# A change to a kernel

A Trainium2 kernel in raw Bass. Each change is traced through the code before it is run; then its result is given, and at the end why.

## The inputs

From the reference program:

~~~python
D_MODEL = 1024
BATCH = 1
SEQ = 1024
DEPTH = 1
CTX_LEN = 256
GRID_W = 64
NORM_EPS = 1e-6
ROPE_BASE = 10000.0
Q_BLOCK = 128
GDN_HEADS = 4
GDN_DK = 128
GDN_DV = 128
GDN_CHUNK = 64
CONV_W = 5
GDN_WIDTH = GDN_HEADS * GDN_DV
GDN_QK = GDN_HEADS * GDN_DK
GDN_CONV_CH = 2 * GDN_QK + GDN_WIDTH
GDN_COLS = GDN_CONV_CH + GDN_WIDTH + 4 * GDN_HEADS
MLA_HEADS = 4
MLA_Q_RANK = 256
MLA_KV_RANK = 128
MLA_NOPE = 64
MLA_ROPE = 32
MLA_V = 64
MLA_WIDTH = MLA_HEADS * MLA_V
MLA_COLS = MLA_Q_RANK + MLA_KV_RANK + MLA_ROPE + MLA_WIDTH
MLA_SCALE = (MLA_NOPE + MLA_ROPE) ** -0.5
DIFF_HEADS = 4
DIFF_QK = 32
DIFF_V = 64
DIFF_WIDTH = DIFF_HEADS * DIFF_V
DIFF_QK_COLS = DIFF_HEADS * 2 * DIFF_QK
DIFF_COLS = 2 * DIFF_QK_COLS + 2 * DIFF_WIDTH
DIFF_SCALE = DIFF_QK ** -0.5
MIX_WIDTH = GDN_WIDTH + MLA_WIDTH + DIFF_WIDTH
IN_COLS = GDN_COLS + MLA_COLS + DIFF_COLS
kernel_name = 'hybrid_parallel_groups_dit_block'
_drawn_inputs = setup_inputs
def setup_inputs(seed: int = 0) -> dict:
    key = jax.random.key(seed)
    ks = jax.random.split(key, 20)
    L = DEPTH
    def nrm(k, shape, s):
        return jax.random.normal(k, shape, jnp.float32) * s
    dt = jnp.exp(jax.random.uniform(ks[11], (L, 2, GDN_HEADS), jnp.float32,
                                    minval=math.log(1e-3), maxval=math.log(1e-1)))
    return {
        'x': nrm(ks[0], (BATCH, SEQ, D_MODEL), 1.0),
        'c': nrm(ks[1], (BATCH, D_MODEL), 1.0),
        'ctx': nrm(ks[2], (BATCH, CTX_LEN, D_MODEL), 1.0),
        'c_ctx': nrm(ks[3], (D_MODEL,), 1.0),
        'ada_w': nrm(ks[4], (L, D_MODEL, 3 * D_MODEL), 0.5 * D_MODEL ** -0.5),
        'ada_b': nrm(ks[5], (L, 3 * D_MODEL), 0.01),
        'pre_gain': 1.0 + nrm(ks[6], (L, D_MODEL), 0.02),
        'post_gain': 1.0 + nrm(ks[7], (L, D_MODEL), 0.02),
        'w_in': nrm(ks[8], (L, D_MODEL, IN_COLS), D_MODEL ** -0.5),
        'gdn_conv': nrm(ks[9], (L, CONV_W, GDN_CONV_CH), CONV_W ** -0.5),
        'gdn_a_log': jnp.log(jax.random.uniform(ks[10], (L, 2, GDN_HEADS), jnp.float32, minval=1.0, maxval=16.0)),
        'gdn_dt_bias': dt + jnp.log(-jnp.expm1(-dt)),
        'gdn_out_gain': 1.0 + nrm(ks[12], (L, GDN_DV), 0.02),
        'mla_q_gain': 1.0 + nrm(ks[13], (L, MLA_Q_RANK), 0.02),
        'mla_w_uq': nrm(ks[14], (L, MLA_Q_RANK, MLA_HEADS * (MLA_NOPE + MLA_ROPE)), MLA_Q_RANK ** -0.5),
        'mla_kv_gain': 1.0 + nrm(ks[15], (L, MLA_KV_RANK), 0.02),
        'mla_w_ukv': nrm(ks[16], (L, MLA_KV_RANK, MLA_HEADS * (MLA_NOPE + MLA_V)), MLA_KV_RANK ** -0.5),
        'diff_lambda': nrm(ks[17], (L, 4, DIFF_QK), 0.1),
        'diff_sub_gain': 1.0 + nrm(ks[18], (L, DIFF_V), 0.02),
        'w_out': nrm(ks[19], (L, MIX_WIDTH, D_MODEL), MIX_WIDTH ** -0.5),
    }
def setup_inputs(seed=0):
    import zlib
    import numpy as np
    out = dict(_drawn_inputs(seed))
    spreads = {}
    factors = {'ada_b': 4.635,
     'pre_gain': 6.936,
     'post_gain': 8.0,
     'gdn_out_gain': 8.0,
     'mla_q_gain': 8.0,
     'mla_w_uq': 3.785,
     'mla_kv_gain': 8.0,
     'diff_lambda': 8.0,
     'diff_sub_gain': 8.0}
    for name, (base, spread) in spreads.items():
        noise = np.random.default_rng([zlib.crc32(name.encode()), seed]).standard_normal(out[name].shape)
        drawn = base * np.exp(spread * noise) if base else spread * noise
        out[name] = __import__('jax').numpy.asarray(drawn.astype(out[name].dtype))
    for name, factor in factors.items():
        out[name] = (out[name] * factor).astype(out[name].dtype)
    return out
~~~

## The kernel

This version passes the check below. Parts that the changes do not touch are left out, as marked.

~~~python
import math
from contextlib import ExitStack
import numpy as np
import concourse.bass as bass
from concourse import mybir
F32 = mybir.dt.float32
ALU = mybir.AluOpType
ACT = mybir.ActivationFunctionType
AX = mybir.AxisListType
P = 128
D = 1024
KD = D // P
LAT, CTX = 1024, 256
TOK = LAT + CTX
NT = TOK // P
NLAT = LAT // P
SEG = 512
H = 4
# ... lines 19 to 24 left out
MLA_NOPE, MLA_ROPE, MLA_V = 64, 32, 64
MLA_QK = MLA_NOPE + MLA_ROPE
# ... lines 27 to 51 left out
def hybrid_block(nc, x, ctx_in, cols_d, const_d, rope_d, ada_w, w_in, w_uq, w_ukv, w_out, out):
    es = ExitStack()
    with es:
# ... lines 55 to 58 left out
        def need(eng, s, n):
            if n > 0:
                eng.wait_ge(s, n)
        ps = es.enter_context(nc.psum_tensor("ps", [P, 8, SEG], F32))
# ... lines 63 to 87 left out
        ident, ones = cst("ident"), cst("ones")
# ... lines 89 to 143 left out
        S = view(20, 2, H * P)
# ... lines 145 to 158 left out
        dk = view(98, 2, TOK)
# ... lines 160 to 167 left out
        QTm = view(0, H, LAT)
        KTm = view(16, H, TOK)
        V_tok = view(148, NT, H * MLA_V)
        cq_sq = view(118, 2, LAT)
        kv_sq = view(126, TOK)
        cq_rn = view(118, LAT)
        kv_rn = view(126, TOK)
        kr_buf = view(122, LAT)
        prob = view(118, 4, TOK)
        wT = view(138, 2, TOK)
        o_tok = view(158, 2, 2 * H * 64)
        d_sq = view(162, H, 64)
        dqz = [view(36, 2 * H, P), view(85, 2 * H, P)]
        NSET = NLAT * 3 * H
        stat = sb("stat", [P, 2 * NSET + 4 * NLAT * 2 * H + 2 * NLAT * H + 16])
        nmax = stat[:, 0:NSET]
# ... lines 184 to 205 left out
        n_sq n_exp n_done mq_mm mq_ev mq_swap mq_t mq_c mq_done mk_mm mk_ev mk_rope mv_mm mv_ev kr_c kr_done
        qz_done sc_mm mx_done p_exp l_inv w_done wt_mm wt_ev_a wt_ev_d pv_mm pv_ev d_sqd d_red d_ln d_exp d_norm ot_mm mix_b
        wo_in y_mm y_sq y_ln y_exp y_scaled x2_in0 x2_in1 y_out0 y_out1 y_added""".split()
        sm = {n: sem(n) for n in names}
# ... lines 210 to 219 left out
        def ntok(kind):
            return LAT if kind in LAT_ONLY else TOK
        def aux_jobs():
            jobs = []
            for i in range(NG + 3):
# ... lines 225 to 230 left out
                if 0 <= t < NG and GDN_TILES[t] == "misc":
                    jobs.append(("logits", t, 0, TOK, i))
                if 0 <= t < NG and GDN_TILES[t] in "kv":
                    for s, w in segments(TOK):
# ... lines 235 to 237 left out
        def aux_at(i, what):
            return [(j, a) for j, a in enumerate(AUX) if a[4] == i and a[0] in what]
# ... lines 240 to 248 left out
        for j in range(len(REST_TILES) + 1):
            if j >= 1:
                kind = REST_TILES[j - 1]
                if kind in ("za", "dq", "dk"):
                    for s, w in segments(LAT):
                        AUX2.append((kind, j - 1, s, w, j))
                if kind == "dv":
                    for s, w in segments(TOK):
                        AUX2.append((kind, j - 1, s, w, j))
                if j == NORM_AT:
                    AUX2 += [("sum_q", -1, s, w, j) for s, w in segments(LAT)]
                    AUX2 += [("sum_kv", -1, s, w, j) for s, w in segments(TOK)]
# ... lines 261 to 268 left out
        ROPED = [j for j, k in enumerate(REST_TILES) if k in ("dq", "dk")]
        ZT = [j for j, k in enumerate(REST_TILES) if k[0] == "z" or k == "dz"]
        CT = [j for j, k in enumerate(REST_TILES) if j not in ZT]
        order = [[8, 9] + list(range(8)), [9, 8] + list(range(7, -1, -1))]
        LATSTEP = [[m for m in range(20) if order[m % 2][m // 2] < NLAT]][0]
        UNITS = [(qb, u) for qb in range(NLAT) for i in range(H) for u in (i, H + i)]
        def sets_of(n):
            qb, u = UNITS[n]
# ... lines 277 to 282 stand in the diff
            sp.dma_start(cols[:, :], cols_d).then_inc(sm["cols_in"], 16)
            sp.dma_start(const[:, :, :], const_d).then_inc(sm["const_in"], 16)
            sp.dma_start(ada[0], ada_w[0]).then_inc(ada_in[0], 16)
            sp.dma_start(ada[1], ada_w[1]).then_inc(ada_in[1], 16)
            for gi, (t0, n) in enumerate(GROUPS):
                for t in range(t0, t0 + n):
                    sp.dma_start(xin[:, t, :], xv[t] if t < NLAT else cv_d[t - NLAT]).then_inc(x_in[gi], 16)
# ... lines 290 to 298 left out
            sp.dma_start(hT_spill, arena[:, 0:KD * TOK]).then_inc(sm["spill"], 16)
# ... lines 300 to 304 left out
            half = KD // 2 * TOK
# ... lines 306 to 320 left out
            sp.wait_ge(sm["mq_done"], H)
# ... lines 322 to 326 left out
            for t in range(NLAT):
                if t == 0:
                    sp.wait_ge(sm["wt_mm"], 3 * len(UNITS))
# ... lines 330 to 339 left out
        def wait_aux(pe, j):
            strict = "gates" in (AUX[j][0], AUX[j - 1][0], AUX[j - 2][0])
            need(pe, sm["aux_read"], j if strict else j - 1)
        def turn_x(pe, gi):
            t0, n = GROUPS[gi]
            for k in range(KD):
                q = gi * KD + k
# ... lines 347 to 351 left out
                for t in range(n):
                    last = nc.tensor.transpose(ps[:, 4 + q % 4, t * P:(t + 1) * P],
                                               xin[:, t0 + t, k * P:(k + 1) * P], ident)
                last.then_inc(sm["xT_mm"], 1)
        def project(pe, i, n, free_sem, free_n, done, parity=None, late_half=None):
            parity = i % 2 if parity is None else parity
            pe.wait_ge(w_in_s[i % W_RING], 16 * (i // W_RING + 1))
            if free_sem is not None:
                need(pe, free_sem, free_n)
            for s, w in segments(n):
                for k in range(KD):
                    if late_half is not None and s == 0 and k == KD // 2:
                        pe.wait_ge(late_half, 16)
                    last = nc.tensor.matmul(ps[:, 3 * parity + s // SEG, 0:w], w_ring[:, i % W_RING, k, :],
                                            hT[:, k, s:s + w], start=(k == 0), stop=(k == KD - 1))
            last.then_inc(done, 1)
        def swap_q(pe, h):
# ... lines 369 to 372 left out
            need(pe, sm["mq_t"], h)
            for s, w in segments(LAT):
                last = nc.tensor.matmul(ps[KR0:KR0 + 32, 6 + s // SEG, 0:w],
                                        cst("swap")[KR0:KR0 + 32, KR0:KR0 + 32],
                                        QTm[KR0:KR0 + 32, h, s:s + w], start=True, stop=True)
            last.then_inc(sm["mq_swap"], 1)
        @block.tensor
        def _(pe):
            mm, tr = nc.tensor.matmul, nc.tensor.transpose
            pe.wait_ge(sm["c_silu"], 1)
            def modulate(piece):
                pe.wait_ge(ada_in[piece], 16)
                need(pe, sm["row_read"], piece)
                b = 6 if piece == 2 else 0
                for k in range(KD):
                    for i in range(2):
                        last = mm(ps[64 * i:64 * i + 2, b + i, :], cs[:, 2 * k:2 * k + 2],
                                  ada[piece][:, k, i * SEG:(i + 1) * SEG], start=(k == 0), stop=(k == KD - 1))
# ... lines 391 to 503 left out
            for i in range(NT):
                for d in range(2):
# ... lines 506 to 510 left out
                    need(pe, sm["s_upd"], m - 1)
                    lat_before = len([q for q in LATSTEP if q <= m - 2])
                    need(pe, sm["o1_done"], lat_before)
                    for h in range(H):
                        last = mm(ps[:, 4 * d, h * P:(h + 1) * P], kT[:, h, cc], S[:, d, h * P:(h + 1) * P],
                                  start=True, stop=True)
                    last.then_inc(sm["ks_mm"], 1)
                    if c < NLAT:
                        need(pe, sm["t2_done"], lat_before)
                        for h in range(H):
                            last = mm(ps[:, 4 * d + 3, h * P:(h + 1) * P], qT[:, h, cc], S[:, d, h * P:(h + 1) * P],
                                      start=True, stop=True)
                        last.then_inc(sm["qs_mm"], 1)
                for d in range(2):
# ... lines 525 to 527 left out
                    for h in range(H):
                        last = mm(ps[:, 4 * d + 1, h * P:(h + 1) * P], Um[:, d, h * P:(h + 1) * P],
                                  R[:, d, h * P:(h + 1) * P], start=True, stop=True)
                    last.then_inc(sm["tr4_mm"], 1)
                for d in range(2):
# ... lines 533 to 535 left out
                    for h in range(H):
                        last = mm(ps[:, 4 * d + 2, h * P:(h + 1) * P], k_tok[:, c, h * P:(h + 1) * P],
                                  Vs[:, d, h * P:(h + 1) * P], start=True, stop=True)
                    last.then_inc(sm["ds_mm"], 1)
                    if c < NLAT:
                        for h in range(H):
                            last = mm(ps[:, 4 * d, h * P:(h + 1) * P], QK[:, d * NLAT + c, h * P:(h + 1) * P],
# ... lines 543 to 545 left out
            for j in range(NR + 1):
# ... lines 547 to 557 left out
                for a, (kind, t, s, w, jj) in enumerate(AUX2):
# ... lines 559 to 562 left out
                    if kind == "za":
                        pe.wait_ge(sm["o_ready"], 1)
                        h = t - first_of["za"]
                        for c in range(w // P):
                            cc = s // P + c
                            last = tr(ps[:, bank, c * P:(c + 1) * P], o_acc[:, cc, h * P:(h + 1) * P], ident)
                    elif kind == "sum_q":
                        pe.wait_ge(sm["n_sq"], 3)
                        for k in range(2):
                            last = mm(ps[:, bank, 0:w], ones, cq_sq[:, k, s:s + w], start=(k == 0), stop=(k == 1))
                    elif kind == "sum_kv":
                        last = mm(ps[:, bank, 0:w], ones, kv_sq[:, s:s + w], start=True, stop=True)
                    elif kind == "swap_kr":
                        pe.wait_ge(sm["kr_back"], 16)
                        last = mm(ps[KR0:KR0 + 32, bank, 0:w], cst("swap")[KR0:KR0 + 32, KR0:KR0 + 32],
                                  krT[KR0:KR0 + 32, s:s + w], start=True, stop=True)
                    else:
                        pe.wait_ge(sm["c_evac"], CT.index(t) + 1)
                        if kind == "dv":
                            for c in range(w // P):
                                last = tr(ps[:, bank, c * P:(c + 1) * P], dvT[:, s + c * P:s + (c + 1) * P], ident)
                        else:
                            src = (dq if kind == "dq" else dk)[:, t - first_of[kind], :]
                            last = mm(ps[:, bank, 0:w], cst("swap"), src[:, s:s + w], start=True, stop=True)
# ... lines 587 to 590 left out
            for h in range(H):
                b = 2 * (h % 2)
                need(pe, sm["mq_ev"], h - 1)
                for s, w in segments(LAT):
                    for k in range(2):
                        last = mm(ps[0:MLA_QK, b + s // SEG, 0:w], uq_sb[:, k, h * MLA_QK:(h + 1) * MLA_QK],
# ... lines 597 to 600 left out
            for v in range(NT // 2):
# ... lines 602 to 605 left out
                for e in range(2):
                    c = 2 * v + e
                    last = mm(ps[:, v % 2, 256 * e:256 * e + 256], ckv[:, c * P:(c + 1) * P],
                              ukv_sb.rearrange("p (h a) -> p h a", h=H)[:, :, MLA_NOPE:], start=True, stop=True)
                last.then_inc(sm["mv_mm"], 1)
            swap_q(pe, H - 1)
            for h in range(H):
                if h == 0:
                    pe.wait_ge(sm["mv_ev"], NT // 2)
                need(pe, sm["mk_ev"], h - 1)
                b = 3 * (h % 2)
                for s, w in segments(TOK):
# ... lines 618 to 645 stand in the diff
                s, w = KSEG[gi]
                if gi == 0:
                    if u < H:
                        pe.wait_ge(sm["p_exp"], sets_of(n)[0] + 1)
                    else:
                        pe.wait_ge(sm["w_done"], qb * H + u - H + 1)
# ... lines 652 to 698 stand in the diff
                    pe.wait_ge(sm["wo_in"], 16 * KD)
                    pe.wait_ge(sm["mix_b"], 2 * NLAT)
                    pe.wait_ge(sm["p_exp"], NSET)
                b = 2 * (t % 2)
                need(pe, sm["y_scaled"], t - 1)
                for i in range(2):
                    for k in range(KD):
                        last = mm(ps[:, b + i, :], mixT[:, k, t * P:(t + 1) * P], wo_sb[k][:, i * SEG:(i + 1) * SEG],
# ... lines 707 to 709 left out
        def _(act):
# ... lines 711 to 714 left out
            def x_stat(gi):
                t0, n = GROUPS[gi]
                act.wait_ge(x_in[gi], 16 * n)
                for t in range(t0, t0 + n):
                    need(act, sm["ssq_done"], t)
# ... lines 720 to 723 left out
                act.wait_ge(sm["rs_done"], 2 * gi + 1)
                A(r, r, ACT.Exp, scale=-0.5).then_inc(sm["rs_done"], 1)
            def rows_out(piece):
                act.wait_ge(sm["ada_mm"], piece + 1)
                need(act, sm["mod_turn"], piece)
                b = 6 if piece == 2 else 0
                A(mod_row[0:2, 0:SEG], ps[0:2, b, :], ACT.Copy)
                A(mod_row[64:66, SEG:D], ps[64:66, b + 1, :], ACT.Copy).then_inc(sm["row_read"], 1)
            rows_out(0)
            for gi, (t0, n) in enumerate(GROUPS):
                x_stat(gi)
                if gi == 0:
                    rows_out(1)
                for k in range(1, KD, 2):
                    q = gi * KD + k
# ... lines 739 to 744 left out
            def turned_out(i):
                for j, (what, t, s, w, _) in aux_at(i, ("turn", "logits")):
                    act.wait_ge(sm["aux_mm"], j + 1)
                    bank = 6 + j % 2
                    if what == "logits":
                        A(gates[:, 0:16 * NT], ps[:, bank, 0:16 * NT], ACT.Copy).then_inc(sm["aux_read"], 1)
# ... lines 751 to 753 left out
                    A(dst[:, s // P:(s + w) // P, h * P:(h + 1) * P],
                      ps[:, bank, 0:w].rearrange("p (c n) -> p c n", n=P), ACT.Copy,
# ... lines 756 to 769 left out
            for i in range(NG + 3):
# ... lines 771 to 774 left out
                if i < NG:
                    act.wait_ge(sm["in_mm"], i + 1)
                    b = 3 * (i % 2)
                    if i == 0:
                        A(misc[:, 0:LAT], ps[:, b:b + 2, :], ACT.Copy)
                        A(misc[:, LAT:TOK], ps[:, b + 2, 0:CTX], ACT.Copy).then_inc(sm["evac_done"], 1)
                    else:
                        if i < 3:
                            act.wait_ge(sm["pad_done"], 6)
                        need(act, sm["conv_step"], 5 * (i - 2))
                        op = A(raw[i % 2][:, 2:2 + LAT], ps[:, b:b + 2, :], ACT.Copy)
                        if GDN_TILES[i] != "q":
                            op = A(raw[i % 2][:, CTX_RAW:CTX_RAW + CTX], ps[:, b + 2, 0:CTX], ACT.Copy)
# ... lines 788 to 790 left out
                if i == 3:
                    act.wait_ge(sm["gp_mm"], 1)
                    A(GP[:, :], ps[:, 6:8, :], ACT.Copy).then_inc(sm["GP_done"], 1)
                t = i - 1
                if 1 <= t < NG:
                    n = LAT if GDN_TILES[t] == "q" else CV_W
                    act.wait_ge(sm["conv_step"], 5 * t)
                    need(act, sm["silu_done"], t - 1)
# ... lines 799 to 811 left out
            for g, group in enumerate(INVERSES):
                for s, c in enumerate(group):
# ... lines 814 to 822 left out
                    A(iv[s]["gbc"], g_[:, c, :].unsqueeze(2).broadcast_to([P, 8, P]), ACT.Copy
                      ).then_inc(sm["gbc_done"], 1)
                for s, c in enumerate(group):
                    act.wait_ge(sm["ex_done"], 8 * (c + 1))
                    A(iv[s]["E"], iv[s]["E"], ACT.Exp).then_inc(sm["e_done"], 1)
                for s, c in enumerate(group):
                    act.wait_ge(sm["tr_mm"], c + 1)
                    act.wait_ge(sm["qk_done"], 2 * min(c + 1, NLAT))
                    A(iv[s]["P"], ps[:, 2 * s, :], ACT.Copy).then_inc(sm["p_done"], 1)
            for m in LATSTEP:
# ... lines 833 to 835 left out
                need(act, sm["oa_done"], len([q for q in LATSTEP if q <= m - 2]))
                for h in range(H):
                    op = A(t2[:, d, h * P:(h + 1) * P], ps[:, 4 * d + 3, h * P:(h + 1) * P], ACT.Copy,
# ... lines 839 to 845 left out
            for j, kind in enumerate(REST_TILES):
# ... lines 847 to 849 left out
                if j in ZT:
                    z = ZT.index(j)
                    need(act, sm["z_done"], z - 1)
# ... lines 853 to 857 left out
                if kind == "dv":
                    need(act, sm["aux2_mm"], len([a for a in AUX2 if a[4] <= j]) if i else 0)
                dst = {"cq": lambda: cq[:, i, :], "ckv": lambda: ckv, "dq": lambda: dq[:, i, :],
                       "dk": lambda: dk[:, i, :], "dv": lambda: dvT}[kind]()
                op = A(dst[:, 0:LAT], ps[:, b:b + 2, :], ACT.Copy, scale=DIFF_SCALE if kind == "dq" else 1.0)
                if kind not in LAT_ONLY:
                    op = A(dst[:, LAT:TOK], ps[:, b + 2, 0:CTX], ACT.Copy)
                op.then_inc(sm["c_evac"], 1)
                if j == NORM_AT:
                    sums = [(a, e) for a, e in enumerate(AUX2) if by_act(e)]
# ... lines 868 to 877 left out
            for h in range(H):
                act.wait_ge(sm["mq_mm"], h + 1)
                b = 2 * (h % 2)
                A(QTm[0:MLA_QK, h, :], ps[0:MLA_QK, b:b + 2, :], ACT.Copy, scale=MLA_SCALE).then_inc(sm["mq_ev"], 1)
            for v in range(NT // 2):
                act.wait_ge(sm["mv_mm"], v + 1)
                A(V_tok[:, 2 * v:2 * v + 2, :], ps[:, v % 2, :].rearrange("p (a b) -> p a b", a=2),
                  ACT.Copy).then_inc(sm["mv_ev"], 1)
            for h in range(H):
                act.wait_ge(sm["mk_mm"], h + 1)
                b = 3 * (h % 2)
                A(KTm[0:MLA_NOPE, h, 0:LAT], ps[0:MLA_NOPE, b:b + 2, :], ACT.Copy)
                A(KTm[0:MLA_NOPE, h, LAT:TOK], ps[0:MLA_NOPE, b + 2, 0:CTX], ACT.Copy).then_inc(sm["mk_ev"], 1)
                if h == 0:
                    act.wait_ge(sm["kr_done"], 1)
                A(KTm[KR0:MLA_QK, h, :], krT[KR0:MLA_QK, :], ACT.Copy).then_inc(sm["mk_rope"], 1)
            def exps(st):
                act.wait_ge(sm["mx_done"], st + 1)
                if st >= 4:
                    prev = [q for q in range(len(UNITS)) if st - 4 in sets_of(q)][0]
                    act.wait_ge(sm["wt_mm"], 3 * (prev + 1))
                if st < 4:
                    act.wait_ge(sm["n_done"], 3)
                b = 3 * (st % 2)
                A(prob[:, st % 4, :], ps[:, b:b + 3, :].rearrange("p a b -> p (a b)")[:, 0:TOK], ACT.Exp,
                  bias=nmax[:, st:st + 1], accum_out=lsum[:, st:st + 1]).then_inc(sm["p_exp"], 1)
            def turned(n, gi):
                s, w = KSEG[gi]
# ... lines 906 to 912 stand in the diff
                  bias=eps_col).then_inc(sm["d_ln"], 1)
# ... lines 914 to 929 stand in the diff
                b = 2 * (t % 2)
                need(act, sm["y_sq"], t)
                A(y_junk, ps[:, b:b + 2, :], ACT.Square, accum_out=yst[:, t:t + 1]).then_inc(sm["y_sq"], 1)
                act.wait_ge(sm["y_sq"], t + 1)
                r = yst[:, NLAT + t:NLAT + t + 1]
                A(r, yst[:, t:t + 1], ACT.Ln, scale=1.0 / D, bias=eps_col).then_inc(sm["y_ln"], 1)
# ... lines 936 to 938 left out
        def _(dve):
# ... lines 940 to 950 left out
            def xn(gi):
                t0, n = GROUPS[gi]
                for t in range(t0, t0 + n):
                    dve.wait_ge(sm["rs_done"], 2 * gi + 2)
                    V.tensor_scalar(xin[:, t, :], xin[:, t, :], rstd[:, t:t + 1], None,
                                    ALU.mult).then_inc(sm["xn_done"], 1)
            def hT_even(gi):
                t0, n = GROUPS[gi]
                m = 0 if t0 < NLAT else 1
                for k in range(0, KD, 2):
                    q = gi * KD + k
# ... lines 962 to 989 left out
            def gate_row():
# ... lines 991 to 993 left out
                V.tensor_tensor(gp_diag, ident.unsqueeze(1).broadcast_to([P, KD, P]),
                                gp_col.unsqueeze(2).broadcast_to([P, KD, P]), ALU.mult).then_inc(sm["diag_done"], 1)
            def gates_d0():
                logits_read = [j for j, a in enumerate(AUX) if a[0] == "logits"][0] + 1
                dve.wait_ge(sm["aux_read"], logits_read)
                V.tensor_tensor(xa, lg[:, :, 8:16], col("dt", 0, 8).unsqueeze(1).broadcast_to([P, NT, 8]),
# ... lines 1000 to 1007 left out
                V.scalar_tensor_tensor(out=g_, in0=sp, scalar=-1.0, in1=ea[:, :].unsqueeze(1).broadcast_to([P, NT, 8]),
                                       op0=ALU.mult, op1=ALU.mult).then_inc(sm["gt_d"], 1)
            def gates_d1():
                gj = [j for j, a in enumerate(AUX) if a[0] == "gates"][0]
                gb = 6 + gj % 2
                dve.wait_ge(sm["aux_mm"], gj + 1)
                V.tensor_copy(gam, ps[:, gb, 0:8 * NT].rearrange("p (c n) -> p c n", n=8)).then_inc(sm["gt_d"], 1)
                V.tensor_copy(tot, ps[:, gb, 128:128 + 8 * NT].rearrange("p (c n) -> p c n", n=8)).then_inc(sm["gt_d"], 1)
# ... lines 1016 to 1024 left out
            for i in range(NG + 1):
# ... lines 1026 to 1029 left out
                if 1 <= i < NG:
                    n = LAT if GDN_TILES[i] == "q" else CV_W
                    dve.wait_ge(sm["evac_done"], i + 1)
                    need(dve, sm["silu_done"], i - 2)
# ... lines 1034 to 1044 left out
                if 1 <= t < NG:
# ... lines 1046 to 1048 left out
                    if GDN_TILES[t] == "v" and t >= 2 and GDN_TILES[t - 2] == "v":
                        dve.wait_ge(sm["aux_mm"], max(j for j, a in enumerate(AUX) if a[1] == t - 2) + 1)
# ... lines 1051 to 1058 left out
            for g, group in enumerate(INVERSES):
# ... lines 1060 to 1067 left out
                for s, c in enumerate(group):
# ... lines 1069 to 1077 left out
                    V.tensor_tensor(Qc, heads(ident), Qc, ALU.subtract).then_inc(sm["q_step"], 1)
# ... lines 1079 to 1086 left out
                        V.tensor_tensor(iv[s]["X"], ps[:, 2 * s, :].rearrange("p (h n) -> p h n", n=P),
                                        heads(cst(f"sib{LEVELS[lev + 1]}")), ALU.mult).then_inc(sm["xs_done"], 1)
# ... lines 1089 to 1092 left out
                            V.tensor_tensor(iv[s]["P"], iv[s]["P"],
                                            ps[:, 2 * s, :].rearrange("p (h n) -> p h n", n=P),
                                            ALU.subtract).then_inc(sm["upd"], 1)
# ... lines 1096 to 1101 left out
            for i in range(NT):
# ... lines 1103 to 1110 left out
                for d in range(2):
# ... lines 1112 to 1116 left out
                    need(dve, sm["qkv_mm"], len([q for q in LATSTEP if q <= m - 2]))
# ... lines 1118 to 1131 left out
            V.tensor_reduce(o_stat[:, 0:NLAT * H], o_sq, AX.X, ALU.add).then_inc(sm["ostat_d"], 1)
# ... lines 1133 to 1140 left out
            V.tensor_reduce(lamt[:, 0:2], lp, AX.X, ALU.add).then_inc(sm["lam_d"], 1)
# ... lines 1142 to 1145 left out
            def latent_norms():
# ... lines 1147 to 1152 left out
                wait_read2(dve, max(a for a, e in enumerate(AUX2) if e[0] == "swap_kr"))
# ... lines 1154 to 1162 left out
            for j in range(len(REST_TILES) + 1):
                if j == NORM_AT + 1:
                    latent_norms()
                if j < len(REST_TILES) and j in ZT:
# ... lines 1167 to 1169 left out
                    wait_read2(dve, max([a for a, e in enumerate(AUX2) if e[0] == "za" and e[1] <= j - 2] or [-1]))
# ... lines 1171 to 1173 left out
                for a, (kind, t, s, w, jj) in enumerate(AUX2):
# ... lines 1175 to 1188 left out
                    elif kind == "dv":
# ... lines 1190 to 1193 left out
                    else:
                        dve.wait_ge(sm["rope_in"], 16)
                        r = ROPED.index(t)
                        if s == 0:
                            need(dve, sm["rope_done"], 2 * r)
# ... lines 1199 to 1201 left out
            for h in range(H):
                dve.wait_ge(sm["mq_swap"], h + 1)
                dve.wait_ge(sm["mq_done"], h) if h else dve.wait_ge(sm["kr_done"], 1)
                V.tensor_tensor(rbuf[rows, :].rearrange("p (a b) -> p a b", a=2), ps[rows, 6:8, :],
                                rope[rows, 1, :].rearrange("p (a b) -> p a b", a=2), ALU.mult).then_inc(sm["mq_t"], 1)
                V.tensor_tensor(QTm[rows, h, :], QTm[rows, h, :], rope[rows, 0, :], ALU.mult).then_inc(sm["mq_c"], 1)
                dve.wait_ge(sm["mq_t"], h + 1)
                dve.wait_ge(sm["mq_c"], h + 1)
                V.tensor_tensor(QTm[rows, h, :], QTm[rows, h, :], rbuf[rows, :], ALU.add).then_inc(sm["mq_done"], 1)
            dve.wait_ge(sm["lam_a"], 1)
            V.tensor_tensor(lamt[:, 5:6], lamt[:, 1:2], lamt[:, 0:1], ALU.subtract).then_inc(sm["lam_d"], 1)
# ... lines 1213 to 1224 stand in the diff
                op.then_inc(sm["l_inv"], 1)
                return linv[0]
            def combine(n):
                qb, u = UNITS[n]
                st = sets_of(n)
                dve.wait_ge(sm["p_exp"], st[-1] + 1)
                v = counted(V.reciprocal(rinv[:, n:n + 1], lsum[:, st[0]:st[0] + 1]))
                if u < H:
                    return
                v = counted(V.reciprocal(rinv1[:, n:n + 1], lsum[:, st[1]:st[1] + 1]))
                dve.wait_ge(sm["l_inv"], v)
                v = counted(V.scalar_tensor_tensor(out=coef[:, n:n + 1], in0=lsum[:, st[0]:st[0] + 1],
                                                   scalar=lamt[:, 6:7], in1=rinv1[:, n:n + 1],
                                                   op0=ALU.mult, op1=ALU.mult))
                dve.wait_ge(sm["l_inv"], v)
                p0, p1 = prob[:, st[0] % 4, :], prob[:, st[1] % 4, :]
                V.scalar_tensor_tensor(out=p0, in0=p1, scalar=coef[:, n:n + 1], in1=p0, op0=ALU.mult,
                                       op1=ALU.add).then_inc(sm["w_done"], 1)
            def turned(n):
                s, w = KSEG[2]
                dve.wait_ge(sm["wt_mm"], 3 * n + 3)
                need(dve, sm["pv_mm"], n - 1)
                V.tensor_copy(wT[:, n % 2, s:s + w], ps[:, 6, 0:w]).then_inc(sm["wt_ev_d"], 1)
            def out_part(n):
# ... lines 1249 to 1255 stand in the diff
            def square(qb):
                dve.wait_ge(sm["pv_ev"], 8 * (qb + 1))
                V.tensor_tensor(d_sq, diff_out(qb), diff_out(qb), ALU.mult).then_inc(sm["d_sqd"], 1)
                dve.wait_ge(sm["d_sqd"], qb + 1)
                V.tensor_reduce(dss[:, 4 * qb:4 * qb + 4], d_sq, AX.X, ALU.add).then_inc(sm["d_red"], 1)
            def normalise(qb):
                dve.wait_ge(sm["d_exp"], qb + 1)
                V.tensor_tensor(diff_out(qb), diff_out(qb),
                                drs[:, 4 * qb:4 * qb + 4].unsqueeze(2).broadcast_to([P, H, 64]),
                                ALU.mult).then_inc(sm["d_norm"], 1)
            def mix(qb):
                dve.wait_ge(sm["ot_mm"], qb + 1)
                mx = mixT[:, :, qb * P:(qb + 1) * P]
                pso = ps[:, 6, :].rearrange("p (i n) -> p i n", n=P)
                V.scalar_tensor_tensor(out=mx[:, 4:6, :], in0=pso[:, 0:2, :], scalar=0.5,
# ... lines 1271 to 1293 stand in the diff
                dve.wait_ge(sm["y_exp"], t + 1)
                if t >= 2:
                    dve.wait_ge(y_out[t % 2], 16 * (t // 2))
                if t == 0:
                    dve.wait_ge(sm["wt_mm"], 3 * len(UNITS))
                b = 2 * (t % 2)
# ... lines 1300 to 1304 left out
        def _(pool):
# ... lines 1306 to 1311 left out
            for i in range(NG + 3):
                t = i - 1
                if 1 <= t < NG:
                    y = y_of(t)
                    if GDN_TILES[t] in "qk":
                        n = ntok(GDN_TILES[t])
                        pool.wait_ge(sm["silu_done"], t)
                        need(pool, sm["fin_done"], QKI.index(t) - 1)
# ... lines 1320 to 1326 left out
            for g, group in enumerate(INVERSES):
                for s, c in enumerate(group):
# ... lines 1329 to 1336 left out
                for lev in range(6):
                    for s, c in enumerate(group):
# ... lines 1339 to 1356 left out
            for i in range(NT + 1):
                for d in range(2):
                    m = 2 * i + d
                    if i < NT:
                        c = order[d][i]
                        need(pool, sm["tr4_mm"], m - 1)
                        G.tensor_tensor(h3(Um[:, d, :]), h3(Q_all[:, c, :]), heads(cst("triu" if d == 0 else "tril")),
                                        ALU.mult).then_inc(sm["um_done"], 1)
                        need(pool, sm["s_upd"], m - 1)
                        G.tensor_tensor(h3(Sg[:, d, :]), h3(S[:, d, :]), per_head(GL[:, c, 4 * d:4 * d + 4]),
                                        ALU.mult).then_inc(sm["sg_done"], 1)
                    if m - 2 in LATSTEP:
# ... lines 1369 to 1371 left out
                        need(pool, sm["oa_done"], li)
# ... lines 1373 to 1378 left out
            for j, kind in enumerate(REST_TILES + [""]):
# ... lines 1380 to 1384 left out
                if j - 1 in ROPED:
# ... lines 1386 to 1388 left out
                    a = max(q for q, e in enumerate(AUX2) if e[1] == t)
                    dst = (dq if kind == "dq" else dk)[:, t - first_of[kind], 0:LAT]
# ... lines 1391 to 1396 left out
            for qb in range(NLAT):
# ... lines 1398 to 1400 left out
                if qb == 1:
                    pool.wait_ge(sm["mk_rope"], H)
                if qb >= 2:
                    pool.wait_ge(sm["sc_mm"], 3 * H * (qb - 1))
                for i in range(2):
                    G.tensor_tensor(dqz[qb % 2][:, 4 * i:4 * i + 4, :],
                                    dq[:, i, qb * P:(qb + 1) * P].unsqueeze(1).broadcast_to([P, 4, P]),
                                    col("quad", 0, 4).unsqueeze(2).broadcast_to([P, 4, P]),
                                    ALU.mult).then_inc(sm["qz_done"], 1)
# ... lines 1410 to 1480 left out
~~~

## The check

Each version is built for the chip and then run in the instruction-level simulator with its race detector on. The run must end, and the outputs must be finite and agree with the reference within bounds. A version can fail by a data race, a semaphore race, a deadlock, NaN or inf, wrong values, a read of memory that it has not written, or a refusal by the build. The simulator fills memory that was never written with NaN and refuses most reads of bytes that still belong to an earlier tile.

## Change 1, to the kernel above

~~~diff
--- before.py
+++ after.py
@@ -277,6 +277,8 @@
             st = 3 * (qb * H + u % H)
             return [st] if u < H else [st + 1, st + 2]
         KSEG = segments(TOK)
+        NU = len(UNITS)
+        PAIRS = NU // 2
         block = es.enter_context(nc.Block())
         @block.sync
         def _(sp):
@@ -618,28 +620,28 @@
                     last = mm(ps[0:MLA_NOPE, b + s // SEG, 0:w], ukv_sb[:, h * P:h * P + MLA_NOPE],
                               ckv[:, s:s + w], start=True, stop=True)
                 last.then_inc(sm["mk_mm"], 1)
-            def scores(n):
+            def scores(st):
+                n, e = (2 * (st // 3), 0) if st % 3 == 0 else (2 * (st // 3) + 1, st % 3 - 1)
                 qb, u = UNITS[n]
                 qc = slice(qb * P, (qb + 1) * P)
-                for e, st in enumerate(sets_of(n)):
-                    if st >= 2:
-                        pe.wait_ge(sm["p_exp"], st - 1)
-                    if st < 2:
-                        pe.wait_ge(sm["mk_ev"], H)
-                        pe.wait_ge(sm["mk_rope"], H)
-                        pe.wait_ge(sm["mq_done"], H)
-                    if e == 0 and u == H:
-                        pe.wait_ge(sm["qz_done"], 2 * (qb + 1))
-                    b = 3 * (st % 2)
-                    for s, w in KSEG:
-                        if u < H:
-                            last = mm(ps[:, b + s // SEG, 0:w], QTm[0:MLA_QK, u, qc], KTm[0:MLA_QK, u, s:s + w],
-                                      start=True, stop=True)
-                        else:
-                            g = 2 * (u - H) + e
-                            last = mm(ps[:, b + s // SEG, 0:w], dqz[qb % 2][:, g, :], dk[:, g // 4, s:s + w],
-                                      start=True, stop=True)
-                    last.then_inc(sm["sc_mm"], 1)
+                if st >= 2:
+                    pe.wait_ge(sm["p_exp"], st - 1)
+                if st < 2:
+                    pe.wait_ge(sm["mk_ev"], H)
+                    pe.wait_ge(sm["mk_rope"], H)
+                    pe.wait_ge(sm["mq_done"], H)
+                if e == 0 and u == H:
+                    pe.wait_ge(sm["qz_done"], 2 * (qb + 1))
+                b = 3 * (st % 2)
+                for s, w in KSEG:
+                    if u < H:
+                        last = mm(ps[:, b + s // SEG, 0:w], QTm[0:MLA_QK, u, qc], KTm[0:MLA_QK, u, s:s + w],
+                                  start=True, stop=True)
+                    else:
+                        g = 2 * (u - H) + e
+                        last = mm(ps[:, b + s // SEG, 0:w], dqz[qb % 2][:, g, :], dk[:, g // 4, s:s + w],
+                                  start=True, stop=True)
+                last.then_inc(sm["sc_mm"], 1)
             def turn_probs(n, gi):
                 qb, u = UNITS[n]
                 slot = sets_of(n)[0] % 4
@@ -652,47 +654,59 @@
                     if n == 0:
                         pe.wait_ge(sm["mq_t"], H)
                     need(pe, sm["wt_ev_d"], n)
-                    if n % 8 == 3 and n > 8:
+                    if n >= 13 and n % 8 == 5:
                         pe.wait_ge(sm["mix_b"], 2 * (n // 8))
+                elif gi == 1:
+                    need(pe, sm["pv_ev"], n - 1)
+                    if n == 1:
+                        pe.wait_ge(sm["wt_ev_a"], 2)
                 else:
-                    pe.wait_ge(sm["wt_ev_a"], 2 * n + gi)
+                    pe.wait_ge(sm["wt_ev_a"], 2 * n + 1)
                 for c in range(w // P):
-                    last = tr(ps[:, 6, c * P:(c + 1) * P], prob[:, slot, s + c * P:s + (c + 1) * P], ident)
+                    last = tr(ps[:, 7 if gi == 1 else 6, c * P:(c + 1) * P], prob[:, slot, s + c * P:s + (c + 1) * P],
+                              ident)
                 last.then_inc(sm["wt_mm"], 1)
-            def pv(n, gi):
+            def pv(n):
                 qb, u = UNITS[n]
-                s, w = KSEG[gi]
-                if gi == 0:
-                    need(pe, sm["pv_ev"], n)
-                if gi < 2:
-                    pe.wait_ge(sm["wt_ev_a"], 2 * n + gi + 1)
-                else:
-                    pe.wait_ge(sm["wt_ev_d"], n + 1)
+                pe.wait_ge(sm["wt_ev_a"], 2 * min(n + 2, NU))
+                pe.wait_ge(sm["wt_ev_d"], n + 1)
+                if n == NU - 1:
+                    pe.wait_ge(sm["pv_ev"], n)
                 V = V_tok if u < H else dv_tok
                 h = u % H
-                for c in range(s // P, (s + w) // P):
-                    last = mm(ps[:, 7, u * 64:u * 64 + 64], wT[:, n % 2, c * P:(c + 1) * P],
+                for c in range(NT):
+                    last = mm(ps[:, 7, 0:64], wT[:, n % 2, c * P:(c + 1) * P],
                               V[:, c, h * 64:h * 64 + 64], start=(c == 0), stop=(c == NT - 1))
-                if gi == 2:
-                    last.then_inc(sm["pv_mm"], 1)
+                last.then_inc(sm["pv_mm"], 1)
             def turn_out(qb, n):
                 pe.wait_ge(sm["d_norm"], qb + 1)
                 pe.wait_ge(sm["wt_ev_d"], n)
                 for i in range(4):
                     last = tr(ps[:, 6, i * P:(i + 1) * P], o_tok[:, qb % 2, i * P:(i + 1) * P], ident)
                 last.then_inc(sm["ot_mm"], 1)
-            NU = len(UNITS)
             scores(0)
-            for n in range(NU + 1):
-                if n + 1 < NU:
-                    scores(n + 1)
-                for gi in range(len(KSEG)):
-                    if n < NU:
-                        turn_probs(n, gi)
-                    if n >= 1:
-                        pv(n - 1, gi)
-                if n >= 8 and n % 8 == 2:
-                    turn_out(n // 8 - 1, n + 1)
+            for i in range(PAIRS + 1):
+                if i < PAIRS:
+                    scores(3 * i + 1)
+                if i >= 1:
+                    turn_probs(2 * i - 1, 0)
+                    turn_probs(2 * i - 1, 1)
+                if i < PAIRS:
+                    scores(3 * i + 2)
+                if i >= 1:
+                    turn_probs(2 * i - 1, 2)
+                    pv(2 * i - 2)
+                if i < PAIRS:
+                    turn_probs(2 * i, 0)
+                    turn_probs(2 * i, 1)
+                if i + 1 < PAIRS:
+                    scores(3 * i + 3)
+                if i < PAIRS:
+                    turn_probs(2 * i, 2)
+                if i >= 1:
+                    pv(2 * i - 1)
+                if i >= 6 and i % H == 2:
+                    turn_out(i // H - 1, 2 * i + 1)
             turn_out(NLAT - 1, NU)
             for t in range(NLAT):
                 if t == 0:
@@ -906,7 +920,7 @@
                 act.wait_ge(sm["wt_mm"], 3 * n + gi + 1)
                 if gi == 0:
                     need(act, sm["pv_mm"], n - 1)
-                A(wT[:, n % 2, s:s + w], ps[:, 6, 0:w], ACT.Copy).then_inc(sm["wt_ev_a"], 1)
+                A(wT[:, n % 2, s:s + w], ps[:, 6 + gi, 0:w], ACT.Copy).then_inc(sm["wt_ev_a"], 1)
             def d_stat(qb):
                 act.wait_ge(sm["d_red"], qb + 1)
                 A(drs[:, 4 * qb:4 * qb + 4], dss[:, 4 * qb:4 * qb + 4], ACT.Ln, scale=1.0 / DIFF_V,
@@ -914,16 +928,20 @@
                 act.wait_ge(sm["d_ln"], qb + 1)
                 A(drs[:, 4 * qb:4 * qb + 4], drs[:, 4 * qb:4 * qb + 4], ACT.Exp, scale=-0.5).then_inc(sm["d_exp"], 1)
             exps(0)
-            for n in range(len(UNITS)):
-                if n >= 8 and n % 8 == 1:
-                    d_stat(n // 8 - 1)
-                coming = sets_of(n + 1) if n + 1 < len(UNITS) else []
-                if len(coming) == 2:
-                    exps(coming[0])
-                turned(n, 0)
-                turned(n, 1)
-                if coming:
-                    exps(coming[-1])
+            for i in range(PAIRS + 1):
+                if i >= 1:
+                    turned(2 * i - 1, 0)
+                    turned(2 * i - 1, 1)
+                if i < PAIRS:
+                    exps(3 * i + 1)
+                if i >= 5 and i % H == 1:
+                    d_stat(i // H - 1)
+                if i < PAIRS:
+                    exps(3 * i + 2)
+                    turned(2 * i, 0)
+                    turned(2 * i, 1)
+                if i + 1 < PAIRS:
+                    exps(3 * i + 3)
             d_stat(NLAT - 1)
             for t in range(NLAT):
                 act.wait_ge(sm["y_mm"], t + 1)
@@ -1213,12 +1231,11 @@
             dve.wait_ge(sm["lam_d"], 5)
             V.tensor_scalar(lamt[:, 6:7], lamt[:, 5:6], -LAM_INIT, None, ALU.add).then_inc(sm["lam_d"], 1)
             dve.wait_ge(sm["lam_d"], 6)
-            def row_max(n):
-                for st in sets_of(n):
-                    dve.wait_ge(sm["sc_mm"], st + 1)
-                    b = 3 * (st % 2)
-                    V.tensor_reduce(nmax[:, st:st + 1], ps[:, b:b + 3, :].rearrange("p a b -> p (a b)")[:, 0:TOK],
-                                    AX.X, ALU.max, negate=True).then_inc(sm["mx_done"], 1)
+            def row_max(st):
+                dve.wait_ge(sm["sc_mm"], st + 1)
+                b = 3 * (st % 2)
+                V.tensor_reduce(nmax[:, st:st + 1], ps[:, b:b + 3, :].rearrange("p a b -> p (a b)")[:, 0:TOK],
+                                AX.X, ALU.max, negate=True).then_inc(sm["mx_done"], 1)
             linv = [0]
             def counted(op):
                 linv[0] += 1
@@ -1249,7 +1266,7 @@
                 qb, u = UNITS[n]
                 dve.wait_ge(sm["pv_mm"], n + 1)
                 dve.wait_ge(sm["l_inv"], linv[0])
-                V.tensor_scalar(o_tok[:, qb % 2, u * 64:u * 64 + 64], ps[:, 7, u * 64:u * 64 + 64],
+                V.tensor_scalar(o_tok[:, qb % 2, u * 64:u * 64 + 64], ps[:, 7, 0:64],
                                 rinv[:, n:n + 1], None, ALU.mult).then_inc(sm["pv_ev"], 1)
             def diff_out(qb):
                 return o_tok[:, qb % 2, H * 64:].rearrange("p (h n) -> p h n", n=64)
@@ -1271,23 +1288,29 @@
                                        in1=mx[:, 4:6, :], op0=ALU.mult, op1=ALU.mult).then_inc(sm["mix_b"], 1)
                 V.scalar_tensor_tensor(out=mx[:, 6:8, :], in0=pso[:, 2:4, :], scalar=lamt[:, 4:5],
                                        in1=mx[:, 6:8, :], op0=ALU.mult, op1=ALU.mult).then_inc(sm["mix_b"], 1)
-            NU = len(UNITS)
             row_max(0)
-            for n in range(NU + 1):
-                if n < NU:
-                    combine(n)
-                if n > 8 and n % 8 == 3:
-                    mix(n // 8 - 1)
-                if n + 1 < NU:
-                    row_max(n + 1)
-                if n < NU:
-                    turned(n)
-                if n >= 1:
-                    out_part(n - 1)
-                if n >= 8 and n % 8 == 0:
-                    square(n // 8 - 1)
-                if n >= 8 and n % 8 == 1:
-                    normalise(n // 8 - 1)
+            for i in range(PAIRS + 1):
+                if i >= 7 and i % H == 3:
+                    mix(i // H - 1)
+                if i < PAIRS:
+                    row_max(3 * i + 1)
+                    row_max(3 * i + 2)
+                if i >= 1:
+                    turned(2 * i - 1)
+                    out_part(2 * i - 2)
+                if i + 1 < PAIRS:
+                    row_max(3 * i + 3)
+                if i < PAIRS:
+                    turned(2 * i)
+                if i >= 1:
+                    out_part(2 * i - 1)
+                if i >= 4 and i % H == 0:
+                    square(i // H - 1)
+                if i >= 5 and i % H == 1:
+                    normalise(i // H - 1)
+                if i < PAIRS:
+                    combine(2 * i)
+                    combine(2 * i + 1)
             normalise(NLAT - 1)
             mix(NLAT - 1)
             for t in range(NLAT):
~~~

### Trace

1. The hunks, in order.
 - Top: `NU = 64` moves to the outer scope and `PAIRS = 32` is added there.
 - `scores` takes a set number `st`; banks 0-2 / 3-5, `sc_mm`.
 - `turn_probs`: gi 1 moves to bank 7; the `mix_b`, `pv_ev` and `wt_ev_a` waits change.
 - `pv` becomes one run of ten matmuls into `ps[:, 7, 0:64]`.
 - PE loop runs over pairs.
 - ACT `turned` reads bank `6 + gi`; ACT loop reordered.
 - DVE `row_max(st)`; `out_part` reads columns 0:64; DVE loop reordered, `combine` last.

2. Numbering. `UNITS` alternates u and H+u, so unit 2i has set 3i and unit 2i+1 has sets 3i+1, 3i+2. `n, e = (2 * (st // 3), 0) if st % 3 == 0 else (2 * (st // 3) + 1, st % 3 - 1)` gives st=0: (0,0); 1: (1,0); 2: (1,1); 95: (63,1). All 96 sets are issued ascending: `scores(0)`, then 3i+1, 3i+2, 3i+3, the last guarded by `i + 1 < PAIRS`. ACT and DVE use the same ascending order, so the `p_exp` and `mx_done` counts still name sets.

3. Score banks. Set st writes banks 3*(st%2).. after `p_exp >= st-1`, meaning set st-2 was exponentiated. `exps(st)` waits `mx_done >= st+1`, so the DVE and ACT reads of a bank do not meet. `dqz` use waits on `qz_done` at e==0, u==H, the first use of each block. Pool rewrites a half after `sc_mm >= 12*(qb-1)`, still exactly the sets through block qb-2.

4. Bank 6. Sequence: T(n,0), T(n,2), T(n+1,0). T(n,2) waits `wt_ev_a >= 2n+1`, the ACT read of T(n,0). T(n+1,0) waits `wt_ev_d >= n+1`, the DVE read. Does turn_out intrude? At i=6 `turn_out(0, 13)` follows T(12,2) and waits `wt_ev_d >= 13`. The next writer is T(13,0): 13%8==5, `mix_b >= 2`. At i=30, `turn_out(6, 61)`, then T(61,0) waits 14. The last one waits 64. All closed.

5. Bank 7 is now shared by ACT reads, DVE reads and two kinds of PE write. PE order: T(0,1), T(1,1), pv(0), T(2,1), pv(1), T(3,1), pv(2)...
 - T(0,1): follows T(0,0), whose `mq_t >= H` covers the swap results' reader.
 - T(1,1): `wt_ev_a >= 2` covers T(0,1).
 - pv(0): `wt_ev_a >= 2*2 = 4` covers T(1,1).
 - T(2,1): `pv_ev >= 1`. pv(1): `wt_ev_a >= 6` covers T(2,1).
 - Middle: T(20,1) waits `pv_ev >= 19`, which is pv(18) drained; pv(19) waits 42, T(20,1) drained.
 - End, i=32: T(63,1) waits `pv_ev >= 62`; pv(62) waits 128; pv(63) has pv(62) before it and waits `pv_ev >= 63`.
 Every handover is gated, so the collision warned of in the Trainium skill's page "PSUM — Partial Sum Buffer" does not arise.

6. Accumulation in bank 7: could a transpose clear bits in the middle of a sum? The ten pv matmuls are consecutive on the PE with no T between them; c=0 starts the group. `out_part` reads the columns written, 0:64, before the next T (step 5). `o_tok` still receives u*64. Closed.

7. `wT[:, n % 2]`. ACT gi 0 waits `pv_mm >= n-1` and gi 1 follows it; DVE waits the same. pv(n) waits `wt_ev_a` for units 0..n+1 and `wt_ev_d >= n+1`, so all ten blocks are present. T calls run in n, gi order, so `wt_mm >= 3n+gi+1` names the right transpose.

8. `prob`, four slots. `exps(3i+1)` replaces set 3i-3, unit 2i-2: `wt_mm >= 6i-3`. `exps(3i+2)` and `exps(3i+3)` replace the two sets of unit 2i-1: `wt_mm >= 6i`. T(2i-1,0) waits `w_done >= i`, so the combine's reads are also behind that count. No slot is overwritten early.

9. Deadlock, iteration 1.
 - PE: scores(4) needs `p_exp` 3; T(1,0) needs `w_done` 1, from `combine(1)` at DVE trip 0, which needs exps(2), ACT trip 0. T(1,1) needs `wt_ev_a` 2. scores(5) needs exps(3), the end of ACT trip 0. T(1,2) needs `wt_ev_a` 3, the first item of ACT trip 1. pv(0) needs `wt_ev_a` 4, `wt_ev_d` 1. T(2,0) needs `wt_ev_d` 2, DVE `turned(1)`. T(2,1) needs `out_part(0)`. scores(6) needs exps(4). T(2,2) needs `wt_ev_a` 5. pv(1) needs 6 and `wt_ev_d` 2.
 - ACT: exps(5) needs `wt_mm` 6, T(1,2), whose own wait ACT has already met; `turned(2,0)` needs `pv_mm` 1. exps(6) needs row_max(6), which follows scores(6).
 - DVE: row_max(4), row_max(5), turned(1) (`wt_mm` 6), out_part(0) (`pv_mm` 1), row_max(6), turned(2) (`wt_mm` 9), out_part(1) (`pv_mm` 2), combine(2), combine(3), the latter on exps(5).
 Does row_max(6) block something scores(6) needs? scores(6) stands behind T(2,0) and T(2,1), served by turned(1) and out_part(0), both earlier on the DVE. No cycle. In general form scores(3i+3) needs only exps(3i+1), and the same order holds.
 Trip 0: T(0,2) needs `wt_ev_a` 1, ACT after exps(2); exps(2) needs scores(2), which waits only on exps(0). Fine.

10. Block epilogues. `square(0)` at i=4 follows out_part(7), so `pv_ev` 8 exists. `d_stat(0)` is ACT i=5; `normalise(0)` is the end of DVE i=5; `turn_out(0)` the end of PE i=6; `mix(0)` the start of DVE i=7, before turned(13), which T(13,0) and its `mix_b` wait feed. Could d_stat starve? The DVE passes square(0) before it needs anything from ACT trip 5. Last trips: d_stat 29 gives 6, turn_out 30 gives 6, mix 31 gives 6, square 32 gives 7; d_stat(7), normalise(7), turn_out(7), mix(7) follow the loops. `o_tok` slot 0 is reused by out_part(16) at i=9, after mix(0) waited for `ot_mm` 1.

11. Scalars. `combine` now ends the trip, yet out_part(2i-2) and out_part(2i-1) need `rinv` from trip i-1; the wait on `linv[0]` covers that count, built in issue order. At i=32 no combine is pending. The chained waits inside `combine` are unchanged, which matters because the Trainium skill's page "VectorE: DVE Perf Modes" says the drain does not protect a same-engine scalar read.

12. Tail. `wt_mm >= 192` still means all transposes out of `prob` are done, and all exps and combines precede T(63,0). The DMA bodies after it are left out. `y_mm` waits `mix_b` 16 and `p_exp` 96, which follow pv(63) through `pv_ev` 64. Operands stay legal: PE writes fp32 PSUM, ACT and DVE read it, and each output fits one bank. No allocation grows.

13. Weighing. No fault was met. The riskiest new access is pv writing bank 7 just after ACT reads T(n+1,1) there; `pe.wait_ge(sm["wt_ev_a"], 2 * min(n + 2, NU))` closes it, with `need(pe, sm["pv_ev"], n - 1)` for the reverse handover. The forecast is a pass, with residual doubt on left-out lines only.

Verdict before the run: it passes the check (chance of passing: 91 in 100).

### Result

The version passed the check.

## Why change 1 passed

A near version failed with a data race:

~~~text
PsumBankConflict: PSUM bank conflict (core 0): PE WRITE(ps) and the earlier Activation READ(ps) both use PSUM bank 7, partitions 0-31, and nothing orders them: the earlier instruction is Activation instruction #282 and engine PE is only synchronized with Activation instructions through #281.
Prior Instruction I-5816 : ACT Activation wait:S[wt_mm]>=2 out=[dt.float32@arena_set+35840:[[47104, 128], [1, 512]]] in=[dt.float32@ps_set+3584:[[4096, 128], [1, 512]], 0, 1, 0] func=ActivationFunctionType.Copy  update:S[wt_ev_a]++1
[cut]
~~~

From that version to this one:

~~~diff
--- before.py
+++ after.py
@@ -659,4 +659,6 @@
                 elif gi == 1:
                     need(pe, sm["pv_ev"], n - 1)
+                    if n == 1:
+                        pe.wait_ge(sm["wt_ev_a"], 2)
                 else:
                     pe.wait_ge(sm["wt_ev_a"], 2 * n + 1)
~~~

Bank 7 now holds both the gi 1 transposes and every `pv` sum, so each handover needs a wait. From unit 2 on, `need(pe, sm["pv_ev"], n - 1)` covers the gi 1 transpose: `pv_ev` counts the DVE drain of `pv(n-2)`. The ACT read of T(n-1,1) is covered too, because `pv(n-2)` first waited `wt_ev_a >= 2n`. For n = 1 that argument is 0, `need` emits nothing, and no `pv` has yet run.

What the PE has waited for by then is weaker. T(0,2) waits `wt_ev_a >= 1`, which is ACT `turned(0, 0)`. The `w_done >= 1` wait of T(1,0) reaches back to `exps(2)`, which ACT issues before `turned(0, 0)`. Nothing covers `turned(0, 1)`.

The message shows this: the prior instruction I-5816 waits `wt_mm >= 2`, reads bank 7 and updates `wt_ev_a`, so it is `turned(0, 1)`, ACT #282. The PE is synchronized only through #281. The message does not name the PE write; it is likely T(1,1), the write the added lines guard.

`if n == 1: pe.wait_ge(sm["wt_ev_a"], 2)` orders it. The deciding rule is the PSUM page's: two engines using one bank and quadrant must be ordered. The message enforces the same.

On a chip. No chip run of this version is shown, and a pass in the simulator leaves that open.

The trace in hindsight. The forecast was right. Step 5 decided it: it lists "T(1,1): `wt_ev_a >= 2` covers T(0,1)", the handover that the near version lost. Step 13 ranked the later `pv` handover as riskiest instead; both are closed in the code.

Step 12 is false in part: "`mix_b` 16 and `p_exp` 96, which follow pv(63)". Only `mix_b` 16 follows it. `p_exp` 96 is `exps(95)`, which comes before T(63,0) and so before `pv(63)`, as the same step says earlier. The conclusion there stands through `mix_b`.

Step 10 is loose in one place: `normalise(0)` is not quite the end of DVE i=5, since `combine(10)` and `combine(11)` follow it in that trip, as step 11 implies. Nothing in the argument turns on it.

The result settles, in the simulator, the deadlock walk of step 9 and the tail, whose DMA bodies are left out.

To carry over. When a PSUM bank starts to be shared and its reuse is guarded by a count such as `need(..., n - 1)`, run the first trips by hand: where the count is 0 the wait vanishes, and the earlier reader needs a wait of its own unless something already waited for covers it.
